# A change to a kernel

A Trainium2 kernel in raw Bass. Each change is traced through the code before it is run; then its result is given, and at the end why.

## The inputs

From the reference program:

~~~python
D_MODEL = 1024
BATCH = 1
SEQ = 512
DEPTH = 2
DEC_BATCH = 8
DEC_SEQ = 1
PAST_LEN = 512
PAGE_SIZE = 128
N_MIXERS = 2
N_HEADS = 16
HEAD_DIM = D_MODEL // N_HEADS
D_FF = 2816
CONV_WIDTH = 31
D_PLE = 256
Q_BLOCK = 128
RMS_EPS = 1e-6
LN_EPS = 1e-5
LOGIT_BIAS_INIT = -7.0
N_ATTN_LAYERS = (DEPTH + 1) // 2
N_CONV_LAYERS = DEPTH // 2
kernel_name = "stickbreaking_conformer_macaron_step"
~~~

The reference program's inputs, by name, type and shape:

~~~text
x_prompt: float32 [1, 512, 1024]
x_sample: float32 [8, 1, 1024]
cache_k: float32 [1, 40, 128, 16, 64]
cache_v: float32 [1, 40, 128, 16, 64]
state_conv: float32 [1, 8, 30, 1024]
page_table: int32 [8, 4]
p_prompt: float32 [2, 1, 512, 256]
p_sample: float32 [2, 8, 1, 256]
norm_ffn1: float32 [2, 1024]
ffn1_wg: float32 [2, 1024, 2816]
ffn1_wu: float32 [2, 1024, 2816]
ffn1_wd: float32 [2, 2816, 1024]
norm_mix: float32 [2, 1024]
attn_w_qkv: float32 [1, 1024, 3072]
attn_q_norm: float32 [1, 64]
attn_k_norm: float32 [1, 64]
attn_logit_bias: float32 [1, 16]
attn_w_o: float32 [1, 1024, 1024]
conv_w_in: float32 [1, 1024, 2048]
conv_w_dw: float32 [1, 31, 1024]
conv_b_dw: float32 [1, 1024]
conv_ln_g: float32 [1, 1024]
conv_ln_b: float32 [1, 1024]
conv_w_out: float32 [1, 1024, 1024]
norm_ffn2: float32 [2, 1024]
ffn2_wg: float32 [2, 1024, 2816]
ffn2_wu: float32 [2, 1024, 2816]
ffn2_wd: float32 [2, 2816, 1024]
norm_ple: float32 [2, 1024]
ple_w_gate: float32 [2, 1024, 1024]
ple_w_proj: float32 [2, 256, 1024]
~~~

## The kernel

This version passes the check below. Parts that the changes do not touch are left out, as marked.

~~~python
from collections import namedtuple
from contextlib import ExitStack
import concourse.bass as bass
from concourse import mybir
F32 = mybir.dt.float32
F32R = mybir.dt.float32r
BF16 = mybir.dt.bfloat16
I32 = mybir.dt.int32
ACT = mybir.ActivationFunctionType
ALU = mybir.AluOpType
AX = mybir.AxisListType
ds = bass.ds
P = 128
D = 1024
KD = D // P
# ... lines 16 to 18 left out
TP = 512
NT = TP // P
NS = 8
T = TP + NS
# ... lines 23 to 25 left out
NP = KD
PG = 4
UNITS = 5
# ... lines 29 to 52 left out
def build(nc, io):
    ctx = ExitStack()
    with ctx:
        def sb(name, shape, dt=F32):
            return ctx.enter_context(nc.sbuf_tensor(name, shape, dt))
        def sem(name):
            return ctx.enter_context(nc.semaphore(name))
# ... lines 60 to 63 left out
        square = sb("square", [P, 2, T])
        sumsq = sb("sumsq", [P, T])
# ... lines 66 to 71 left out
        ident = sb("ident", [P, P])
# ... lines 73 to 91 left out
        h_hi, h_lo = phase_memory(R1, ("h_hi", [P, KD, T], F32R), ("h_lo", [P, KD, T], F32R))
        x_tok, xs_tok, vec_rows, tap_rows, not_before, taps_j = phase_memory(
            RA, ("x_tok", [P, NT, D], F32), ("xs_tok", [NS, D], F32), ("vec_rows", [VECS, P], F32),
            ("tap_rows", [TAPS * KD // 2, 2, P], F32), ("not_before", [P, P], F32),
            ("taps_j", [P, 4, KD, GROUPS], F32))
        s_act2, wx_hi, s_sum = phase_memory(
            R1, ("s_act2", [P, 2, T], F32), ("wx_hi", [P, 3, BLK], F32R), ("s_sum", [P, 4, BLK], F32))
        wx_lo, wd_hi, wd_lo = phase_memory(
            2 * T * 4 + 7 * BLK * 4, ("wx_lo", [P, 3, BLK], F32R), ("wd_hi", [P, KD * P], F32R), ("wd_lo", [P, KD * P], F32R))
        a_hi, a_lo = phase_memory(RA, ("a_hi", [P, FP, T], F32R), ("a_lo", [P, FP, T], F32R))
# ... lines 102 to 104 left out
        (o_hi, o_lo, k_f, sg_p, sg_m, a_t, kc, vc, zs, runs, aw) = phase_memory(
            RA, ("o_hi", [P, KD, T], F32R), ("o_lo", [P, KD, T], F32R), ("k_f", [P, T], F32),
            ("sg_p", [P, UNITS, TP], F32), ("sg_m", [P, 4, TP], F32), ("a_t", [P, 2, 4, 3, P], F32),
            ("kc", [P, PG, D], F32), ("vc", [P, PG, D], F32),
            ("zs", [P, 2, PG, NH], F32), ("runs", [P, PG, NH], F32), ("aw", [P, 2, PG, Q], F32))
        q_all, = phase_memory(RA, ("q_all", [P, KD, T], F32))
        g_pad, g4, own_a, own_b = phase_memory(
            RA, ("g_pad", [P, 2, PAD + TP], F32), ("g4", [P, 2, 4, GW], F32), ("own_a", [P, 2, TP], F32), ("own_b", [P, 2, TP], F32))
        y, mean_4, diag4, st_rows, st = phase_memory(
            RH, ("y", [P, KD, T], F32), ("mean_4", [P, T], F32), ("diag4", [P, KD, 4, GROUPS, Q], F32),
            ("st_rows", [4 * PAD, 2, D], F32), ("st", [P, KD, NS, PAD], F32))
        g_last, cv_tok = phase_memory(RT, ("g_last", [P, KD, PAD + NS], F32), ("cv_tok", [PAD + NS, D], F32))
        c_hi, c_lo = phase_memory(RA, ("c_hi", [P, KD, T], F32R), ("c_lo", [P, KD, T], F32R))
        p_hi, p_lo, pp, out_tok, outs_tok = phase_memory(
            RA, ("p_hi", [P, KP, T], F32R), ("p_lo", [P, KP, T], F32R), ("pp", [P, KD, T], F32),
            ("out_tok", [P, 2, NT, P], F32), ("outs_tok", [NS, D], F32))
        ps = ctx.enter_context(nc.psum_tensor("ps", [P, 4, 2, 512], F32))
        s_gate2, s_up2 = s_all[:, 0:2, :], s_all[:, 2:4, :]
        in_s, in_w = s_all[:, :, :].rearrange("p a (b n) -> p (a b) n", b=2), w_raw1[:, :].rearrange("p (b n) -> p b n", b=8)
        h_sum = (in_s, in_s, in_w, in_s)
        k_raw, v_f, qk_r = s_up, s_act, s_prod
        k_tok = log_ms[:, 0:TP].rearrange("p (n f) -> p n f", n=NT)
# ... lines 127 to 133 stand in the diff
        diag_rows = nc.dram_tensor("diag_rows", (KD, P, 4 * GROUPS * Q), F32, kind="Internal").ap()
        g_rows = nc.dram_tensor("g_rows", (2, P, PAD + TP), F32, kind="Internal").ap()
        y_sum, d_sum, dev = sumsq, log_ms, s_prod
        q_rows = nc.dram_tensor("q_rows", (NS, D), F32, kind="Internal").ap()
        def halves(ap):
            return ap.rearrange("p (b n) -> p b n", b=2)
# ... lines 140 to 145 left out
        slab_lo = sem("slab_lo")
        slab_used = sem("slab_used")
        evac = sem("evac")
# ... lines 149 to 233 left out
        def load_slab(sp, n, j, src, kt):
            if not isinstance(n, int) or n:
                sp.wait_ge(slab_lo, n - 1)
            dst = w_raw[:, j, 0:kt * P].rearrange("p (k c) -> p k c", k=kt)
            sp.dma_start(dst, src).then_inc(slab_in[j], 16)
        def split_hi(act, n, half, j, cols=KD * P):
            act.wait_ge(slab_in[j], 16 * half + 16)
            if not isinstance(n, int) or n:
                act.wait_ge(slab_used, n - 1)
            act.activation(w_hi[:, j, 0:cols], w_raw[:, j, 0:cols], ACT.Copy).then_inc(slab_hi, 1)
        def split_lo(dve, n, j, cols=KD * P):
            dve.wait_ge(slab_hi, n + 1)
            dve.tensor_tensor(w_lo[:, j, 0:cols], w_raw[:, j, 0:cols], w_hi[:, j, 0:cols].bitcast(F32),
                              ALU.subtract).then_inc(slab_lo, 1)
# ... lines 248 to 258 left out
        def x_post_act(act, at_, layer, which, m, m2):
# ... lines 260 to 262 left out
            act.wait_ge(evac, at_["tile"] + m + 1)
            act.activation(h_hi[:, ds(m, 1), :].rearrange("p a t -> p (a t)"), xm, ACT.Copy,
                           scale=gain_col(layer, which, m)).then_inc(h_hi_ok, 1)
            act.activation(square[:, m2, :], xm, ACT.Square).then_inc(sq_ok, 1)
        def x_post_dve(dve, at_, layer, which, m):
            dve.wait_ge(h_hi_ok, at_["ht"] + m + 1)
            dve.scalar_tensor_tensor(h_lo[:, ds(m, 1), :].rearrange("p a t -> p (a t)"),
                                     x[:, ds(m, 1), :].rearrange("p a t -> p (a t)"), gain_col(layer, which, m),
                                     h_hi[:, ds(m, 1), :].rearrange("p a t -> p (a t)").bitcast(F32),
                                     ALU.mult, ALU.subtract).then_inc(h_lo_ok, 1)
        def x_add_pool(pool, at_, m, m2, first=False):
            pool.wait_ge(sq_ok, at_["xt"] + m + 1)
            if first:
                if at_["norm"]:
                    pool.wait_ge(stat_mm, at_["norm"])
                pool.tensor_copy(sumsq[:, :], square[:, m2, :]).then_inc(acc_ok, 1)
            else:
                pool.wait_ge(acc_ok, at_["xt"] + m)
                pool.tensor_tensor(sumsq[:, :], sumsq[:, :], square[:, m2, :], ALU.add).then_inc(acc_ok, 1)
# ... lines 282 to 287 left out
        def stat_act(act, a, s=3):
            act.preload_act_table_set(LOG_EXP)
            act.wait_ge(stat_mm, a["norm"] + 1)
            act.activation(halves(log_ms[:, :]), slot(s), ACT.Ln, scale=1.0 / D, bias=eps[:, 0:1]).then_inc(log_ok, 1)
            act.wait_ge(log_ok, a["norm"] + 1)
            act.activation(rms[:, :], log_ms[:, :], ACT.Exp, scale=-0.5).then_inc(rms_ok, 1)
        def scaled(dve, out, s, n):
            dve.wait_ge(slab_used, n + 1)
            dve.tensor_tensor(halves(out), slot(s), halves(rms[:, :]), ALU.mult).then_inc(evac, 1)
        def add_to_x(dve, s, n, m, factor):
            dve.wait_ge(slab_used, n + 1)
            xm = x[:, ds(m, 1), :].rearrange("p a (b n) -> p (a b) n", b=2)
            dve.scalar_tensor_tensor(xm, slot(s), factor, xm, ALU.mult, ALU.add).then_inc(evac, 1)
# ... lines 301 to 306 left out
        for part, pairs in enumerate(PARTS):
# ... lines 308 to 384 left out
        def up_load(sp, fi, u):
# ... lines 386 to 388 left out
            for n in range(2):
                if u == 0 and fi:
                    sp.wait_ge(slab_lo, n_in - 1 + n)
                elif u == 1 and fi == 2:
                    sp.wait_ge(h7_lo_ok, 12 * fi + 12)
                elif u == 1 and fi:
                    sp.wait_ge(slab_used, n_mix + 1)
# ... lines 396 to 402 left out
        def down_load(sp, fi, d):
# ... lines 404 to 415 left out
            sp.dma_start(down_raw(st).rearrange("p (k c) -> p k c", k=st.kt),
                         w[:, k0:k0 + st.kt, 2 * st.i * P:(2 * st.i + 2) * P]).then_inc(last_in[st.i] if st.part == LAST else down_in, 16)
# ... lines 418 to 434 left out
        def sums_dve(dve, fi, u, first, last):
            a11, a12, a21, a22 = (quarter(u % 2, b, o) for b in range(2) for o in range(2))
            s1, s3, s2, s4 = (s_sum[:, b, :].rearrange("p (k c) -> p k c", c=P) for b in range(4))
            for b, (out, one, two, op) in list(enumerate(((s1, a21, a22, ALU.add), (s3, a11, a21, ALU.subtract),
                                                          (s2, s1, a11, ALU.subtract), (s4, a12, s2, ALU.subtract))))[first:last]:
                if b == 0:
# ... lines 441 to 444 left out
                    elif fi:
                        dve.wait_ge(slab_used, at["up1", 1]["slab"] if fi == 2 else at["mixout", fi // 2]["slab"])
# ... lines 447 to 462 left out
        def mixed_act(act, fi, m):
# ... lines 464 to 471 left out
            else:
                act.wait_ge(evac, b["tile"] + m + 1)
            act.activation(st[:, 2 * n:2 * n + 2, :].rearrange("p b t -> p (b t)"), xm, ACT.Copy,
                           scale=gain_col(layer, 2 * second, m)).then_inc(h_in_ok, 1)
            def squared():
                if b["xt"] or m > 1:
                    act.wait_ge(acc_ok, b["xt"] + m - 1)
                act.activation(square[:, m % 2, :], xm, ACT.Square).then_inc(sq_ok, 1)
            act.wait_ge(h_in_ok, KD * fi + m + 1)
            if n == 0:
                act.activation(h7_hi[:, i, 0, :], st[:, 0, :], ACT.Copy).then_inc(h7_hi_ok, 1)
                squared()
            else:
                act.activation(h7_hi[:, i, 1:3, :], st[:, 2:4, :], ACT.Copy).then_inc(h7_hi_ok, 1)
                act.wait_ge(h_sum_ok, 16 * fi + 4 * i + 4)
                act.activation(h7_hi[:, i, 3:7, :], st[:, 4:8, :], ACT.Copy).then_inc(h7_hi_ok, 1)
                squared()
        def squares_dve(dve, fi, m):
            b = before_of(fi)
            dve.wait_ge(sq_ok, b["xt"] + m + 1)
            if m == 1:
                dve.wait_ge(stat_mm, b["norm"])
                dve.tensor_tensor(sumsq[:, :], square[:, 0, :], square[:, 1, :], ALU.add).then_inc(acc_ok, 2)
            elif m:
                dve.wait_ge(acc_ok, b["xt"] + m)
                dve.tensor_tensor(sumsq[:, :], sumsq[:, :], square[:, m % 2, :], ALU.add).then_inc(acc_ok, 1)
# ... lines 498 to 518 left out
        def up_hi(act, fi, u, r):
# ... lines 520 to 526 left out
            elif r in (0, 4) and n_in:
                act.wait_ge(slab_used, n_in - 1 + r // 4)
            act.activation(split_target(w_hi, wx_hi, r), split_source(u, r), ACT.Copy).then_inc(part_hi, 1)
# ... lines 530 to 533 left out
        def down_hi_act(act, fi, d):
# ... lines 535 to 545 left out
            act.activation(down_slot(w_hi, wd_hi, st), down_raw(st), ACT.Copy).then_inc(down_hi, 1)
# ... lines 547 to 551 left out
        def ffn_act(act, fi):
            layer, second = divmod(fi, 2)
            _, up, down = ffn_of(fi)
            def kept(st, p, n):
                act.wait_ge(part_mm, up_mm(fi, st.n, p))
                act.activation(block_of(st, n), bank_of(BANK[p - 1]), ACT.Copy).then_inc(kept_ok, 1)
# ... lines 558 to 575 left out
            for s, st in enumerate(PLAN):
                u, final = st.n, st.kind != "down" and st.n == len(UPS) - 1
                if st.kind != "down":
# ... lines 579 to 601 left out
                    if st.kind == "up":
                        act.wait_ge(prod_ok, up["hid"] + st.q + 1)
                        act.activation(a_hi[:, hidden_at(st), :], s_up2, ACT.Copy).then_inc(a_hi_ok, 1)
# ... lines 605 to 614 left out
        def ffn_add(dve, fi, st, n):
            dve.wait_ge(part_mm, down_mm(fi, st.n, n + 1))
            xm = halves(x[:, 2 * st.i + n, :])
            dve.scalar_tensor_tensor(xm, down_bank(st, n), 0.5, xm, ALU.mult, ALU.add).then_inc(
                evac if st.part == LAST else x_part, 1)
        def ffn_dve(dve, fi):
# ... lines 621 to 633 left out
            def whole_block(st):
# ... lines 635 to 638 left out
                dve.tensor_tensor(c, c, rms[:, :].unsqueeze(1).broadcast_to([P, 2, T]), ALU.mult).then_inc(scaled_ok, 1)
                if st.kind == "up":
                    dve.wait_ge(scaled_ok, scale_at(fi, st.n) + 1)
                    dve.wait_ge(act_fn, up["fn"] + st.q + 1)
                    dve.tensor_tensor(s_up2, s_act2[:, :, :], s_up2, ALU.mult).then_inc(prod_ok, 1)
# ... lines 644 to 708 left out
        def ffn_pe(pe, fi):
# ... lines 710 to 740 left out
            def down(st):
                d = st.n
                if d == 0:
                    pe.wait_ge(evac, up["tile"])
# ... lines 745 to 751 left out
                else:
                    pe.wait_ge(evac, down_tile + 2 * st.i - 2)
# ... lines 754 to 768 left out
            for s, st in enumerate(PLAN):
# ... lines 770 to 772 left out
                if s == 0:
                    if fi == 0:
                        pe.wait_ge(vec_ok, 4)
                    elif fi == 3:
                        pe.wait_ge(evac, at["mixout", 1]["tile"] + 4)
# ... lines 778 to 782 left out
                for p in range(4 if s == 0 else 0, 7):
# ... lines 784 to 793 left out
                    if s == 0 and p == 5:
                        pe.wait_ge(evac, up["tile"])
# ... lines 796 to 836 left out
        def load_pool(pool):
            pool.memset(ident[:, :], 0.0).then_inc(const_set, 1)
# ... lines 839 to 855 left out
            pool.tensor_copy(ident_b[:, :], ident[:, :]).then_inc(const_ok, 1)
            pool.tensor_copy(before_b[:, :], not_before[:, :]).then_inc(const_ok, 1)
            pool.tensor_tensor(head_at[:, :], ident[:, 0:NH], ident[:, Q:Q + NH], ALU.add).then_inc(const_ok, 1)
            for n in (2, 3):
                pool.wait_ge(const_ok, 6 + n)
                pool.tensor_tensor(head_at[:, :], head_at[:, :], ident[:, n * Q:n * Q + NH], ALU.add).then_inc(const_ok, 1)
# ... lines 862 to 865 left out
        def load_pe(pe):
            pe.wait_ge(const_ok, 1)
            pe.wait_ge(first_in[0], 32)
            def turned(m):
                if m >= 2:
                    pe.wait_ge(evac, m - 1)
                for n in range(NT):
                    pe.transpose(ps[:, m % 2, 0, n * P:(n + 1) * P], x_tok[:, n, m * P:(m + 1) * P], ident[:, :])
                pe.transpose(ps[:, m % 2, 1, 0:NS], xs_tok[:, m * P:(m + 1) * P], ident[0:NS, 0:NS]).then_inc(load_t, 1)
# ... lines 875 to 887 left out
        def load_dve(dve):
            def x_in(m):
                dve.wait_ge(load_t, m + 1)
                dve.tensor_copy(x[:, m, 0:TP], ps[:, m % 2, 0, :])
                dve.tensor_copy(x[:, m, TP:T], ps[:, m % 2, 1, 0:NS]).then_inc(evac, 1)
# ... lines 893 to 902 left out
            dve.tensor_scalar(minus_bias[:, :], ps[:, 2, 1, 0:NH], -1.0, None, ALU.mult).then_inc(vec_ok, 1)
            dve.tensor_scalar(qk_gain[:, 0:1], qk_gain[:, 0:1], HD ** -0.5, None, ALU.mult).then_inc(vec_ok, 1)
# ... lines 905 to 917 left out
        M = at["mix", 0]
        k_cache_in = [sem(f"k_cache_in{g}") for g in range(PG)]
        v_cache_in = [sem(f"v_cache_in{g}") for g in range(PG)]
        sq_qk = sem("sq_qk")
        head_mm = sem("head_mm")
        head_log = sem("head_log")
        head_r = sem("head_r")
        qk_ok = sem("qk_ok")
        qt_mm = sem("qt_mm")
# ... lines 927 to 932 stand in the diff
        vt_ok = sem("vt_ok")
        k_out = sem("k_out")
        v_out = sem("v_out")
        kq_ok = sem("kq_ok")
        kp_ok = sem("kp_ok")
        z_mm = sem("z_mm")
# ... lines 939 to 941 left out
        a_ok = sem("a_ok")
# ... lines 943 to 960 left out
        TURNED = UNITS + 1
        OS = TURNED + UNITS
# ... lines 963 to 967 left out
        cs_ps = ps[:, 0, 1, HALF:HALF + PG * NH]
        def on_gpsimd(b, g):
            return b == 0
        def kp_count(b, g):
            return PG if b else g + 1
# ... lines 973 to 976 left out
        def qkv_src(c, hp):
            return io["attn_w_qkv"][0].rearrange("(k p) f -> p k f", p=P)[:, :, ds(c * D + hp * P, P)]
        q_at = lambda m: (s_gate, s_up)[m % 2]
        r_at = lambda m: (s_act, s_prod)[m % 2]
        def attn_sp(sp):
# ... lines 982 to 984 left out
            def page_of(cache, dst, done, b, g):
                page = sp.value_load(pages[0:1, b * PG + g:b * PG + g + 1], min_val=0, max_val=cache.shape[1] - 1)
                rows = cache[0].rearrange("n p h d -> n p (h d)")[ds(page, 1), :, :]
                sp.dma_start(dst[:, g, :], rows.rearrange("a p f -> p (a f)")).then_inc(done[g], 16)
            def k_page(b, g):
                page_of(io["cache_k"], kc, k_cache_in, b, g)
            def v_page(b, g):
                page_of(io["cache_v"], vc, v_cache_in, b, g)
            def q_spread(b):
                sp.dma_start(q_bc, q_rows[b:b + 1, :].broadcast_to([P, D])).then_inc(q_bc_in, 16)
# ... lines 995 to 998 left out
            sp.wait_ge(first_in[3], 16)
            sp.wait_ge(part_mm, part_at(0, STEPS))
            for g in range(PG):
                k_page(0, g)
            for g in range(PG):
                v_page(0, g)
# ... lines 1005 to 1015 stand in the diff
                    sp.wait_ge(kq_ok, PG * b - kp_count(b - 1, PG - 1))
                q_spread(b)
                for g in range(PG):
                    sp.wait_ge(zs_ok, 5 * (b - 1) + g + 1)
                    k_page(b, g)
            for hp in range(NP):
# ... lines 1022 to 1025 left out
                if hp >= 2:
                    sp.wait_ge(sv_mm, hp - 1)
                    for g in range(PG):
# ... lines 1029 to 1037 left out
                elif hp + 2 == NS:
                    for g in range(PG):
                        sp.wait_ge(zs_ok, 5 * (NS - 1) + g + 1)
                        page_of(io["cache_v"], kc, k_cache_in, NS - 1, g)
        def attn_pe(pe):
            n0, t0 = M["slab"], M["tile"]
            def part(n, j, s, kts, wait_k=None):
                return products(pe, slot(s), j, 0, kts, h_hi, h_lo, 0, kts[0] == 0, kts[-1] == KD - 1, wait_k)
            def whole(n, j, wait_k=None):
                pe.wait_ge(slab_lo, n + 1)
                pe.wait_ge(evac, t0 - n0 + n - 1)
                part(n, j, j, range(KD), wait_k).then_inc(slab_used, 1)
            def head_sums(m, c, s):
                pe.wait_ge(sq_qk, m + 1)
                for b in range(2):
                    ins = pe.matmul(ps[:, s, b, 0:HALF], head_ones[:, :], square[:, c, b * HALF:(b + 1) * HALF],
                                    start=True, stop=True)
                ins.then_inc(head_mm, 1)
            whole(n0, 0, lambda k: pe.wait_ge(h_lo_ok, M["ht"] - KD + k + 1))
            pe.wait_ge(evac, t0)
            stat_pe(pe, M)
            whole(n0 + 1, 1)
            head_sums(0, 0, 2)
            whole(n0 + 2, 0)
            pe.wait_ge(rms_ok, M["norm"] + 1)
            head_sums(1, 1, 3)
            whole(n0 + 3, 1)
            pe.wait_ge(head_log, 1)
            head_sums(2, 0, 2)
            with pe.Fori(2, NP // 2) as half:
                for j in range(2):
                    m = 2 * half + j
                    whole(n0 + m, j)
                    pe.wait_ge(head_log, m - 2)
                    head_sums(m - 1, 1 - j, 3 - j)
            def transposed(src, s, done):
# ... lines 1074 to 1085 stand in the diff
                if hp:
                    pe.wait_ge(zw_ok, 4 * hp)
                else:
                    pe.wait_ge(head_log, NP + 1)
                pe.wait_ge(qk_ok, NP + hp + 1)
                transposed(k_f, 0, kt_mm)
            def v_turned(hp):
                pe.wait_ge(evac, t0 + NP + 2 * hp + 2)
                transposed(v_f, 1, vt_mm)
            def bank_free(hp, use):
# ... lines 1096 to 1101 left out
                if use_ < TURNED:
                    pe.wait_ge(sg_ok, UNITS * hp_ + min(use_, UNITS - 1) + 1)
                elif use_ < OS:
                    pe.wait_ge(at_ok, UNITS * hp_ + use_ - TURNED + 1)
# ... lines 1106 to 1109 left out
            def scores(hp, units):
                if units[0] == 0:
                    pe.wait_ge(qk_ok, NP + hp + 1)
                if hp == 0 and units[0] == 2:
                    pe.wait_ge(qt_ok, 2)
                for u in units:
                    bank_free(hp, u)
                for n in range(2):
                    for u in units:
                        for hd, i, c in UNIT[u][n:n + 1]:
                            r = slice(hd * HD, hd * HD + HD)
                            pe.matmul(bank(hp, u)[:, c:c + (i + 1) * P], q_all[r, hp, i * P:(i + 1) * P],
# ... lines 1122 to 1137 left out
            def turned(hp, u):
                pe.wait_ge(a_ok, UNITS * hp + u + 1)
# ... lines 1140 to 1145 left out
            def output_a(hp):
                pe.wait_ge(at_ok, UNITS * hp + 4)
# ... lines 1148 to 1155 left out
            def output_b(hp):
                pe.wait_ge(at_ok, UNITS * hp + 5)
# ... lines 1158 to 1162 left out
            def sample_values(b):
# ... lines 1164 to 1166 left out
                for g in range(PG):
                    if b < NS - 1:
                        pe.wait_ge(v_cache_in[g], 16 * b + 16)
                    else:
                        pe.wait_ge(k_cache_in[g], 16 * NS + 16)
                for c in range(2):
                    for g in range(PG):
                        ins = pe.matmul(sv_banks(b)[c][g * Q:(g + 1) * Q, :], aw[:, b % 2, g, :], v[:, g, c * TP:(c + 1) * TP],
# ... lines 1175 to 1186 left out
            def sample_sums(b):
# ... lines 1188 to 1191 left out
                pe.matmul(cs_ps[:, 0:(PG - 1) * NH], ones[:, :],
                          runs[:, 0:PG - 1, :].rearrange("p g c -> p (g c)"), start=False, stop=True).then_inc(cs_mm, 1)
            def chunk(hp, c):
                s = c // 4
                n = n0 + NP + 2 * hp + 2 + s
                if c % 4 == 0:
                    pe.wait_ge(slab_lo, n + 1)
                    pe.wait_ge(evac, t0 + NP + 2 * hp + 1 + s)
# ... lines 1200 to 1207 left out
                if hp + 1 < NP:
                    ins = part(n, s, s, range(c % 4 * 2, c % 4 * 2 + 2))
                    if c % 4 == 3:
                        ins.then_inc(slab_used, 1)
                else:
                    if c == 0:
# ... lines 1214 to 1225 stand in the diff
                scores(hp, (0, 1))
                scores(hp, (2, 3))
                v_turned(hp)
                scores_last(hp)
                chunk(hp, 0)
                chunk(hp, 1)
# ... lines 1232 to 1282 left out
        def attn_out_pe(pe):
            n0, t0 = at["mixout", 0]["slab"], at["mixout", 0]["tile"]
# ... lines 1285 to 1288 left out
            for m in range(2):
                products(pe, slot(m), m, 0, range(KD), o_hi, o_lo, 0, True, True, None, (1,)).then_inc(slab_used, 1)
            with pe.Fori(1, KD // 2) as half:
                for j in range(2):
                    m = 2 * half + j
                    pe.wait_ge(slab_lo, n0 + m + 1)
                    pe.wait_ge(evac, t0 + m - 1)
                    products(pe, slot(j), j, 0, range(KD), o_hi, o_lo, 0, True, True).then_inc(slab_used, 1)
        def attn_act(act, prev):
            n0, t0 = M["slab"], M["tile"]
            def squares(m, src, c, t):
                act.wait_ge(evac, t + 1)
                act.activation(square[:, c, :], src[:, :], ACT.Square).then_inc(sq_qk, 1)
            def factor(m, s, dst):
                if not isinstance(m, int) or m:
                    act.wait_ge(head_r, m)
                act.wait_ge(head_mm, m + 1)
# ... lines 1306 to 1311 stand in the diff
                if not isinstance(m, int) or m > 2:
                    if not isinstance(m, int) or m > 4:
                        act.wait_ge(qk_ok, m - 4)
                    factor(m - 3, 3 - j, r_at(1 - j))
            for j in range(2):
                hi_free(act, 0, j)
                split_hi(act, n0 + j, n0 // 2, j)
                prev(j)
            stat_act(act, M)
            for m in range(2, 6):
                q_step(m, m // 2, m % 2)
# ... lines 1323 to 1328 stand in the diff
                squares(NP + hp, k_raw, 0, t0 + NP + 2 * hp)
            def k_factor(hp):
                act.wait_ge(qk_ok, NP + hp)
# ... lines 1332 to 1341 stand in the diff
                act.wait_ge(kt_mm, hp + 1)
                act.activation(k_tok[:, :, :].rearrange("p n f -> p (n f)"), flat(0), ACT.Copy).then_inc(kt_ok, 1)
                act.activation(kvs_tok[:, 0, :], ps[0:NS, 0, 1, 0:P], ACT.Copy).then_inc(kt_ok, 1)
                act.wait_ge(kt_ok, 2 * hp + 2)
                act.dma_start(io["new_k_prompt"][0, 0].rearrange("(n p) h d -> p n (h d)", p=P)[:, :, ds(hp * P, P)],
                              k_tok[:, :, :]).then_inc(k_out, 16)
                act.dma_start(io["new_k_sample"][0].rearrange("b a h d -> b (a h d)")[:, ds(hp * P, P)],
                              kvs_tok[:, 0, :]).then_inc(k_out, 16)
            def v_tokens(hp):
# ... lines 1351 to 1355 left out
                act.activation(v_tok[hp % 2].rearrange("p n f -> p (n f)"), flat(1), ACT.Copy).then_inc(vt_ok, 1)
                act.activation(kvs_tok[:, 1, :], ps[0:NS, 1, 1, 0:P], ACT.Copy).then_inc(vt_ok, 1)
# ... lines 1358 to 1362 left out
            def sigmoids(hp, u):
                n = UNITS * hp + u
                act.wait_ge(z_mm, n + 1)
                if n >= 4:
                    act.wait_ge(a_ok, n - 3)
                if hp:
                    act.wait_ge(t_mm, n - UNITS + 1)
                spans = ((UNIT[u][0][0], 0, TP, u),) if u < 4 else ((0, 0, 2 * P, 4), (1, 2 * P, TP, 5))
# ... lines 1371 to 1378 left out
            def turned(hp, u):
                act.wait_ge(t_mm, UNITS * hp + u + 1)
# ... lines 1381 to 1383 left out
                if u < 4:
                    hd, i, c = UNIT[u][0]
                    dst = a_t[:, hd, :, i - 1, :]
                else:
                    dst, src = a_t[:, :, 0:2, 0, :], src.rearrange("p (e s) t -> p e s t", e=2)
                act.activation(dst, src, ACT.Copy).then_inc(at_ok, 1)
# ... lines 1390 to 1402 left out
                act.wait_ge(ls_ok, 3 * b + 2)
                act.activation(ls[:, :, :], ls[:, :, :], ACT.Ln, bias=1.0).then_inc(ls_ok, 1)
            def sample_hi(b):
                act.wait_ge(os_mm, b + 1)
                act.activation(sample_at(o_hi, b), os_at(b), ACT.Copy).then_inc(os_hi_ok, 1)
            k_squares(0)
# ... lines 1409 to 1415 stand in the diff
            def pair_out(hp):
                act.wait_ge(o_mm, hp + 1)
                act.activation(o_hi[:, ds(hp, 1), 0:TP].rearrange("p a t -> p (a t)"), bank(hp, OUT),
                               ACT.Copy).then_inc(o_hi_ok, 1)
            for hp in range(NP - 1):
                sigmoids(hp, 0)
# ... lines 1422 to 1465 left out
        def attn_dve(dve, prev_evac, prev_lo):
            n0, t0 = M["slab"], M["tile"]
            def normed(m, dst, src, factor, c):
                dve.wait_ge(head_r, m + 1)
                dve.scalar_tensor_tensor(dst, src[:, :], qk_gain[:, c:c + 1], factor[:, :],
                                         ALU.mult, ALU.mult).then_inc(qk_ok, 1)
            def q_normed(m, j):
                dve.wait_ge(evac, t0 + m + 1)
                normed(m, q_all[:, ds(m, 1), :].rearrange("p a t -> p (a t)"), q_at(j), r_at(j), 0)
            def q_step(m, j):
                if not isinstance(m, int) or m > 4:
                    dve.wait_ge(qk_ok, m - 3)
                elif m == 4:
                    dve.wait_ge(qk_ok, 1)
# ... lines 1480 to 1494 left out
            def k_evac(hp):
                dve.wait_ge(qk_ok, NP + hp)
# ... lines 1497 to 1501 left out
            def ready(hp):
                dve.wait_ge(evac, t0 + NP + 2 * hp + 1)
                if hp:
                    dve.wait_ge(z_mm, UNITS * hp)
# ... lines 1506 to 1514 left out
            def weights(hp, u):
# ... lines 1516 to 1518 left out
                dve.tensor_tensor(sg_p[:, u, 0:TP - 1], sg_p[:, u, 0:TP - 1], sg_m[:, n % 4, 1:TP],
                                  ALU.mult).then_inc(a_ok, 1)
            def page_scores(b, g):
                if on_gpsimd(b, g):
                    dve.wait_ge(kp_ok, kp_count(b, g))
                else:
                    dve.wait_ge(q_bc_in, 16 * b + 16)
                    dve.wait_ge(k_cache_in[g], 16 * b + 16)
                    dve.tensor_tensor(kc[:, g, :], kc[:, g, :], q_bc, ALU.mult).then_inc(kq_ok, 1)
                    dve.wait_ge(kq_ok, PG * b + g + 1 - kp_count(b, g))
# ... lines 1529 to 1533 left out
            def page_bias(b):
                z = zs[:, b % 2, :, :]
                dve.wait_ge(zs_ok, 5 * b + 4)
                dve.tensor_tensor(z, z, bias[:, :].unsqueeze(1).broadcast_to([P, PG, NH]), ALU.add).then_inc(zs_ok, 1)
# ... lines 1538 to 1552 left out
            def sample_own(b):
# ... lines 1554 to 1556 left out
                for c in range(2):
                    dve.tensor_tensor(own_heads[c].rearrange("p j (h d) -> p j h d", d=HD),
# ... lines 1559 to 1561 left out
                                      ALU.mult).then_inc(sv_ok, 1)
# ... lines 1563 to 1578 left out
            for hp in range(NP):
# ... lines 1580 to 1593 left out
                if more:
# ... lines 1595 to 1597 left out
                    if hp == 0:
                        for g in range(PG):
# ... lines 1600 to 1616 left out
                    sample_own(hp - 1)
                    sample_lo(hp - 2)
                    sample_lo(hp - 1)
                    pair_lo(hp)
                    sample_own(hp)
                    sample_lo(hp)
# ... lines 1623 to 1638 stand in the diff
        state_ok = sem("state_ok")
        g_ok = sem("g_ok")
        g4_in = [sem("g4_in0"), sem("g4_in1")]
        diag4_ok = sem("diag4_ok")
        diag_rows_in = sem("diag_rows_in")
        diag4_in = [sem(f"diag4_in{k}") for k in range(KD)]
# ... lines 1645 to 1664 left out
        def conv_sp(sp):
            n0 = C["slab"]
            def both(k):
                for c in range(2):
                    src = io["conv_w_in"][0].rearrange("(k p) f -> p k f", p=P)[:, :, ds(c * D + k * P, P)]
# ... lines 1670 to 1697 left out
        def conv_pe(pe):
            n0, t0 = C["slab"], C["tile"]
            def tile(k, c, wait_h=False):
                pe.wait_ge(slab_lo, n0 + 2 * k + c + 1)
                pe.wait_ge(evac, t0 + 2 * k + c - 1)
                wait_k = (lambda k: pe.wait_ge(h_lo_ok, C["ht"] - KD + k + 1)) if wait_h else None
                products(pe, slot(c), c, 0, range(KD), h_hi, h_lo, 0, True, True, wait_k).then_inc(slab_used, 1)
# ... lines 1705 to 1722 left out
            pe.wait_ge(evac, t0)
# ... lines 1724 to 1746 left out
            pe.wait_ge(evac, t0 + 2 * KD)
# ... lines 1748 to 1760 left out
        CO = at["mixout", 1]
        def conv_out_sp(sp):
            w = io["conv_w_out"][0]
            for s in range(4):
                sp.wait_ge(slab_lo, CO["slab"] + s - 1)
# ... lines 1766 to 1769 left out
        def conv_out_pe(pe):
            n0, t0 = CO["slab"], CO["tile"]
# ... lines 1772 to 1775 left out
            for s in range(3):
                pe.wait_ge(slab_lo, n0 + s + 1)
# ... lines 1778 to 1781 left out
                ins.then_inc(slab_used, 1)
            pe.wait_ge(slab_lo, n0 + 4)
            pe.wait_ge(c_lo_ok, KD)
            for m in range(4):
                for kk in range(2):
                    ins = add(3, kk, m)
                ins.then_inc(early_mm if m < 3 else slab_used, 1)
            for m in range(4, KD):
                pe.wait_ge(slab_lo, n0 + m + 1)
                pe.wait_ge(evac, t0 + (m - 3 if m < 6 else m - 1))
                products(pe, slot(m % 2), m % 2, 0, range(KD), c_hi, c_lo, 0, True, True).then_inc(slab_used, 1)
# ... lines 1793 to 1806 left out
        def conv_out_dve(dve):
            n0 = CO["slab"]
            def add(m):
                if m < 3:
                    dve.wait_ge(early_mm, m + 1)
                else:
                    dve.wait_ge(slab_used, n0 + m + 1)
                s = m if m < 4 else m % 2
                xm = halves(x[:, m, :])
                dve.tensor_tensor(xm, slot(s), xm, ALU.add).then_inc(evac, 1)
# ... lines 1817 to 1832 left out
        def conv_act(act, prev):
# ... lines 1834 to 1838 left out
            def sigmoid(k):
                act.wait_ge(evac, C["tile"] + 2 * k + 2)
# ... lines 1841 to 1845 left out
            def squared(k):
# ... lines 1847 to 1849 left out
                act.activation(square[:, k % 2, :], dev[:, :], ACT.Square).then_inc(ysq_ok, 1)
# ... lines 1851 to 1861 left out
            act.activation(cv_tok[:, :], ps[0:PAD + NS, 0, :, :].rearrange("p b t -> p (b t)"), ACT.Copy).then_inc(tail_ok, 1)
# ... lines 1863 to 1870 left out
            for k in range(KD):
# ... lines 1872 to 1875 left out
                act.activation(c_hi[:, k, :], y[:, k, :], ACT.Copy).then_inc(c_hi_ok, 1)
        def conv_dve(dve, prev_evac, prev_lo):
            n0, t0 = C["slab"], C["tile"]
# ... lines 1879 to 1891 left out
            def state_sum():
                dve.wait_ge(state_ok, 3)
                dve.tensor_tensor(st[:, :, :, :], st[:, :, :, :],
                                  taps[:, 0:PAD * KD].rearrange("p (w k) -> p k w", k=KD).unsqueeze(2).broadcast_to(
                                      [P, KD, NS, PAD]), ALU.mult).then_inc(st_prod, 1)
                dve.wait_ge(st_prod, 1)
                dve.tensor_reduce(y[:, :, TP:T], st[:, :, :, :], AX.X, ALU.add).then_inc(ys_ok, 1)
# ... lines 1899 to 1903 left out
            def gated(k):
# ... lines 1905 to 1907 left out
                dve.tensor_tensor(g_pad[:, k % 2, PAD:PAD + TP], s_up[:, 0:TP], s_act[:, 0:TP], ALU.mult).then_inc(g_ok, 1)
                dve.tensor_tensor(g_last[:, k, :], s_up[:, TP - PAD:T], s_act[:, TP - PAD:T], ALU.mult).then_inc(g_ok, 1)
# ... lines 1910 to 1928 left out
            def finish(k):
# ... lines 1930 to 1938 left out
                dve.tensor_tensor(y[:, k, 0:TP], own_a[:, k % 2, :], own_b[:, k % 2, :], ALU.add).then_inc(y_ok, 1)
# ... lines 1940 to 1945 left out
            for k in range(1, KD):
# ... lines 1947 to 1958 left out
                if k == 5:
                    dve.wait_ge(ln_mm, 1)
                    dve.tensor_scalar(halves(mean_4[:, :]), slot(2), 2.0 / D, None, ALU.mult).then_inc(mean_4_ok, 1)
# ... lines 1962 to 1970 left out
            dve.scalar_tensor_tensor(halves(dev[:, :]), slot(2), 1.0 / D, halves(mean_4[:, :]),
                                     ALU.mult, ALU.subtract).then_inc(off_ok, 1)
            def centred(k):
# ... lines 1974 to 1976 left out
                if k < 5:
                    yk = halves(y[:, k, :])
                    dve.scalar_tensor_tensor(yk, slot(2), 1.0 / D, yk, ALU.mult, ALU.subtract).then_inc(yc_ok, 1)
# ... lines 1980 to 1986 left out
            dve.scalar_tensor_tensor(halves(s_gate[:, :]), slot(1), 1.0 / D, halves(s_act[:, :]),
                                     ALU.mult, ALU.subtract).then_inc(off_ok, 1)
            dve.tensor_scalar(halves(dev[:, :]), slot(2), 1.0 / D, None, ALU.mult).then_inc(mean_ok, 1)
# ... lines 1990 to 1992 left out
            for k in range(KD):
                dve.wait_ge(yc_ok, k + 1)
                dve.scalar_tensor_tensor(y[:, k, :], y[:, k, :], -1.0, s_up[:, :], ALU.mult, ALU.mult).then_inc(yn_ok, 1)
# ... lines 1996 to 2005 left out
        def diags_pool(pool):
            n0 = at["up1", 1]["slab"]
            pool.wait_ge(slab_used, n0)
# ... lines 2009 to 2012 left out
            pool.tensor_tensor(ident4[:, :], ident[:, 0:Q], ident[:, Q:2 * Q], ALU.add).then_inc(ident4_ok, 1)
            for g in (2, 3):
                pool.wait_ge(ident4_ok, g - 1)
                pool.tensor_tensor(ident4[:, :], ident4[:, :], ident[:, g * Q:(g + 1) * Q], ALU.add).then_inc(ident4_ok, 1)
            pool.wait_ge(ident4_ok, 3)
            pool.wait_ge(tap4_in, 64)
        def diag_pool(pool, k):
            if k:
                pool.wait_ge(diag_rows_in, 16 * k)
            pool.tensor_tensor(diag_made[:, :, :, :], ident4[:, :].unsqueeze(1).unsqueeze(1).broadcast_to([P, 4, GROUPS, Q]),
                               tap4[:, :, k, :].unsqueeze(3).broadcast_to([P, 4, GROUPS, Q]), ALU.mult).then_inc(diag4_ok, 1)
            pool.wait_ge(diag4_ok, k + 1)
            pool.dma_start(diag_rows[k], diag_made[:, :, :, :].rearrange("p g i c -> p (g i c)")).then_inc(diag_rows_in, 16)
        def conv_sums_pool(pool):
# ... lines 2027 to 2036 left out
            def add_d(k):
                pool.wait_ge(ysq_ok, k + 1)
                if k == 0:
                    pool.wait_ge(rms_ok, C["norm"] + 1)
                    pool.tensor_copy(d_sum[:, :], square[:, 0, :]).then_inc(d_sum_ok, 1)
                else:
                    pool.wait_ge(d_sum_ok, k)
                    pool.tensor_tensor(d_sum[:, :], d_sum[:, :], square[:, k % 2, :], ALU.add).then_inc(d_sum_ok, 1)
# ... lines 2045 to 2062 left out
        def ple_sp(sp, a, layer):
            n0 = a["slab"]
            for g in range(2):
                src = io["ple_w_proj"][layer].rearrange("(k p) f -> p k f", p=P)[:, :, g * 4 * P:(g + 1) * 4 * P]
                raw_free(sp, 2 * layer + 1, g)
                sp.wait_ge(slab_lo, n0 + g - 1)
# ... lines 2069 to 2080 left out
        def ple_pe(pe, a, layer):
            n0, t0 = a["slab"], a["tile"]
            pe.wait_ge(p_in, 32 * (layer + 1))
            pe.wait_ge(evac, t0 - 2)
            for k in range(KP):
                for n in range(NT):
                    pe.transpose(ps[:, 2 + k, 0, n * P:(n + 1) * P], p_tok[:, n, k * P:(k + 1) * P], ident[:, :])
                pe.transpose(ps[:, 2 + k, 1, 0:NS], ps_tok[:, k * P:(k + 1) * P], ident[0:NS, 0:NS]).then_inc(p_t, 1)
# ... lines 2089 to 2164 left out
        def ple_dve(dve, a, layer, prev_evac, prev_lo):
            n0, t0 = a["slab"], a["tile"]
# ... lines 2167 to 2229 left out
        after = {}
# ... lines 2231 to 2296 left out
~~~

## The check

Each version is built for the chip and then run in the instruction-level simulator with its race detector on. The run must end, and the outputs must be finite and agree with the reference within bounds. A version can fail by a data race, a semaphore race, a deadlock, NaN or inf, wrong values, a read of memory that it has not written, or a refusal by the build. The simulator fills memory that was never written with NaN and refuses most reads of bytes that still belong to an earlier tile.

## Change 1, to the kernel above

~~~diff
--- before.py
+++ after.py
@@ -127,7 +127,7 @@
         v_tok = (s_gate[:, 0:TP].rearrange("p (n f) -> p n f", n=NT), sumsq[:, 0:TP].rearrange("p (n f) -> p n f", n=NT))
         kvs_tok = ps_tok[:, :].rearrange("p (c f) -> p c f", c=2)
         q_bc = p_tok[:, :, :].rearrange("p n f -> p (n f)")
-        q_row = (square[0:NS, 1, 0:TP], sumsq[0:NS, 0:TP])
+        q_row = (a_t[0:NS, 0, 0:2, :, :].rearrange("p a b t -> p (a b t)")[:, 0:TP], sumsq[0:NS, 0:TP])
         own_heads = (w_raw[:, :, D:D + 2 * P], square[:, 1, 0:TP].rearrange("p (j f) -> p j f", j=2))
         ls, sps = (w_raw[:, j, D + 2 * P:D + 2 * P + PG * NH].rearrange("p (g c) -> p g c", g=PG) for j in range(2))
         taps_rows = nc.dram_tensor("taps_rows", (P, 4 * KD * GROUPS), F32, kind="Internal").ap()
@@ -927,6 +927,8 @@
         qt_ok = sem("qt_ok")
         q_rows_in = sem("q_rows_in")
         q_bc_in = sem("q_bc_in")
+        q_half_in = sem("q_half_in")
+        q_half_rows = sem("q_half_rows")
         kt_mm = sem("kt_mm")
         vt_mm = sem("vt_mm")
         kt_ok = sem("kt_ok")
@@ -1005,11 +1007,11 @@
             for hp in range(2):
                 for c in range(2):
                     kv(hp, c)
-            for c in range(2):
-                sp.wait_ge(qt_ok, c + 1)
-                sp.dma_start(q_rows[:, c * TP:(c + 1) * TP], q_row[c]).then_inc(q_rows_in, 16)
-            sp.wait_ge(q_rows_in, 32)
-            q_spread(0)
+            sp.wait_ge(qt_ok, 2)
+            sp.dma_start(q_rows[:, TP:D], q_row[1]).then_inc(q_rows_in, 16)
+            sp.wait_ge(q_rows_in, 16)
+            sp.wait_ge(q_half_rows, 16)
+            sp.dma_start(q_bc[:, TP:D], q_rows[0:1, TP:D].broadcast_to([P, D - TP])).then_inc(q_bc_in, 16)
             def next_keys(b):
                 sp.wait_ge(kp_ok, kp_count(b - 1, PG - 1))
                 if b > 1:
@@ -1074,12 +1076,11 @@
                 for n in range(NT):
                     pe.transpose(ps[:, s, 0, n * P:(n + 1) * P], src[:, n * P:(n + 1) * P], ident[:, :])
                 pe.transpose(ps[0:NS, s, 1, 0:P], src[:, TP:T], ident[:, :]).then_inc(done, 1)
-            def q_turned():
-                pe.wait_ge(qk_ok, NP)
-                for c in range(2):
-                    for k in range(4):
-                        ins = pe.transpose(ps[0:NS, 3, c, k * P:(k + 1) * P], q_all[:, 4 * c + k, TP:T], ident[:, :])
-                    ins.then_inc(qt_mm, 1)
+            def q_turned(c):
+                pe.wait_ge(qk_ok, NP // 2 * (c + 1))
+                for k in range(4):
+                    ins = pe.transpose(ps[0:NS, 3, c, k * P:(k + 1) * P], q_all[:, 4 * c + k, TP:T], ident[:, :])
+                ins.then_inc(qt_mm, 1)
             def k_sums(hp):
                 head_sums(NP + hp, 0, 0)
             def k_turned(hp):
@@ -1214,12 +1215,17 @@
                         pe.wait_ge(o_lo_ok, hp)
                     products(pe, slot(s), s, 0, range(c % 4 * 2, min(c % 4 * 2 + 2, KD - 1)), o_hi, o_lo, 0,
                              c % 4 == 0, False, None, (0,))
-            whole(n0 + NP, 0)
+            pe.wait_ge(slab_lo, n0 + NP + 1)
+            pe.wait_ge(evac, t0 + NP - 1)
+            part(n0 + NP, 0, 0, range(KD // 2))
             pe.wait_ge(head_log, NP - 2)
+            q_turned(0)
+            part(n0 + NP, 0, 0, range(KD // 2, KD)).then_inc(slab_used, 1)
+            pe.wait_ge(qt_ok, 1)
             head_sums(NP - 1, 1, 3)
             whole(n0 + NP + 1, 1)
             k_sums(0)
-            q_turned()
+            q_turned(1)
             k_turned(0)
             pe.wait_ge(const_ok, 10)
             for hp in range(NP - 1):
@@ -1306,6 +1312,9 @@
                 act.activation(halves(log_ms[:, :]), slot(s), ACT.Ln, scale=1.0 / HD, bias=eps[:, 0:1]).then_inc(head_log, 1)
                 act.wait_ge(head_log, m + 1)
                 act.activation(dst[:, :], log_ms[:, :], ACT.Exp, scale=-0.5).then_inc(head_r, 1)
+            def q_copied(c):
+                act.wait_ge(qt_mm, c + 1)
+                act.activation(q_row[c], ps[0:NS, 3, c, :], ACT.Copy).then_inc(qt_ok, 1)
             def q_step(m, half, j):
                 split_hi(act, n0 + m, n0 // 2 + half, j)
                 squares(m - 2, q_at(j), j, t0 + m - 2)
@@ -1323,6 +1332,9 @@
             with act.Fori(3, NP // 2 + 1) as half:
                 for j in range(2):
                     q_step(2 * half + j, half, j)
+            q_copied(0)
+            act.wait_ge(qt_ok, 1)
+            act.dma_start(q_rows[:, 0:TP], q_row[0]).then_inc(q_half_rows, 16)
             act.wait_ge(qk_ok, NP - 2)
             factor(NP - 1, 3, s_prod)
             def k_squares(hp):
@@ -1332,10 +1344,6 @@
                 if hp:
                     act.wait_ge(k_out, 32 * hp)
                 factor(NP + hp, 0, qk_r)
-            def q_copied():
-                for c in range(2):
-                    act.wait_ge(qt_mm, c + 1)
-                    act.activation(q_row[c], ps[0:NS, 3, c, :], ACT.Copy).then_inc(qt_ok, 1)
             def k_tokens(hp):
                 if hp:
                     act.wait_ge(k_out, 32 * hp)
@@ -1409,7 +1417,8 @@
             split_hi(act, n0 + NP + 2, (n0 + NP) // 2 + 1, 0)
             k_factor(0)
             act.preload_act_table_set(SIGMOIDS)
-            q_copied()
+            q_copied(1)
+            act.wait_ge(q_half_rows, 16)
             k_tokens(0)
             def next_v(hp):
                 split_hi(act, n0 + NP + 2 * hp + 3, (n0 + NP) // 2 + hp + 1, 1)
@@ -1623,16 +1632,15 @@
         def attn_pool(pool):
             pool.wait_ge(part_mm, part_at(0, STEPS))
             pool.memset(aw[:, :, :, :], 0.0).then_inc(aw_set, 1)
-            for b in range(NS):
-                if not on_gpsimd(b, PG - 1):
-                    continue
-                pool.wait_ge(q_bc_in, 16 * b + 16)
-                if b:
-                    pool.wait_ge(a_ok, UNITS * b)
-                for g in range(PG):
-                    if on_gpsimd(b, g):
-                        pool.wait_ge(k_cache_in[g], 16 * b + 16)
-                        pool.tensor_tensor(kc[:, g, :], kc[:, g, :], q_bc, ALU.mult).then_inc(kp_ok, 1)
+            pool.wait_ge(q_half_rows, 16)
+            pool.dma_start(q_bc[:, 0:TP], q_rows[0:1, 0:TP].broadcast_to([P, TP])).then_inc(q_half_in, 16)
+            pool.wait_ge(q_half_in, 16)
+            for g in range(PG):
+                pool.wait_ge(k_cache_in[g], 16)
+                pool.tensor_tensor(kc[:, g, 0:TP], kc[:, g, 0:TP], q_bc[:, 0:TP], ALU.mult)
+            pool.wait_ge(q_bc_in, 16)
+            for g in range(PG):
+                pool.tensor_tensor(kc[:, g, TP:D], kc[:, g, TP:D], q_bc[:, TP:D], ALU.mult).then_inc(kp_ok, 1)
         C = at["mix", 1]
         state_in = sem("state_in")
         state_mm = sem("state_mm")
~~~

### Trace

1. Hunks in order.
 - `q_row[0]` moves from `square` row 1 to the first 512 floats of `a_t[0:NS, 0, 0:2]`; `q_row[1]` stays in `sumsq`.
 - Two semaphores are added: `q_half_in`, `q_half_rows`.
 - SP stores only the right half of `q_rows` and loads only the right half of `q_bc`.
 - `q_turned` takes a half `c`.
 - PE splits slab n0+8 in two, with `q_turned(0)` between.
 - ACT's `q_copied` takes `c`; copy 0 and its store come before `factor(NP - 1, ...)`, copy 1 stays before `k_tokens(0)` and gains a wait.
 - Pool loads the left half of `q_bc` itself and multiplies `kc` in halves.

2. Is the new `q_row[0]` a legal view? `a_t` is [P,2,4,3,128]; the index 0 leaves [8,2,3,128], contiguous at 768 elements, cut to 512. The ACT output is [8,512] and `ps[0:NS, 3, c, :]` is [8,512]. Both start at partition 0. Legal.

3. Are those bytes live? In RA, `o_hi` and `o_lo` take 16640 bytes each, `k_f` 2080, `sg_p` 10240, `sg_m` 8192, so `a_t` begins at 53792. `q_all` covers 0 to 16640, with no overlap. The FFN's `h7_hi` is read by PE matmuls, and ACT writes only after `act.wait_ge(qt_mm, c + 1)`, a later PE instruction; the Trainium skill states that MATMULs complete in program order. The next printed writer of `a_t` is `turned` on ACT, after `act.wait_ge(q_half_rows, 16)` in front of `k_tokens(0)`. That wait closes the DMA's read.

4. Does `q_turned(0)` find slot 3 free? The last earlier use is in the PE loop at m=6: `head_sums(5, 1, 3)`. ACT's `factor(5, 3, ...)` comes in `q_step(8)` (j=0, slot 3-0). `pe.wait_ge(head_log, NP - 2)` is 6, so logs 0 to 5 are done and slot 3 has been read. `factor(6)` uses slot 2, another bank. No collision there.

5. Its data: `pe.wait_ge(qk_ok, NP // 2 * (c + 1))` gives 4 for c=0. `qk_ok` rises once for each normalised q tile in order, so tiles 0 to 3 of `q_all` are ready, exactly `4 * 0 + k`. For c=1 the value is 8 and tiles 4 to 7 are ready.

6. Does a transpose amid an open accumulation damage slot 0? `part` passes start as `kts[0] == 0` and stop as `kts[-1] == KD - 1`: range(0,4) is True/False, range(4,8) False/True. The transposes write bank (3,0), while the open groups are in slot 0's two banks. A `first_mm` clears bits only in its own bank, so the sums survive. The entry waits `slab_lo` n0+9 and `evac` t0+7 equal those of `whole(n0 + 8, 0)`.

7. The second use of slot 3: `head_sums(7, 1, 3)` overwrites both its banks. `pe.wait_ge(qt_ok, 1)` stands before it, incremented by ACT's copy of bank (3,0). Then `factor(7)` reads slot 3, DVE normalises tile 7, `qk_ok` becomes 8, and only then does `q_turned(1)` write bank (3,1). Ordered. `scores` still waits `qt_ok` 2 at units 2, 3.

8. Can PE, ACT and DVE wait in a ring? ACT runs `q_step` for m=6,7,8,9. At m=9: `split_hi` of n0+9 needs `slab_used` n0+8, which means slabs up to n0+7; `squares(7)` needs `evac` t0+8, which is tile 7; `factor(6)` needs `head_mm` 7, from the PE loop at m=7. None needs the completion of slab n0+8. ACT therefore reaches `q_copied(0)`, PE gives `qt_mm` 1 after `head_log` 6 and `qk_ok` 4, ACT gives `qt_ok` 1, PE goes on, and `factor(7)` gets `head_mm` 8. ACT's wait `qk_ok` 6 needs tile 5's factor, already made. DVE's `q_step` body is left out; from its printed waits, nothing asks for slab n0+8 ahead of tile 3's normalisation. No ring appears.

9. ACT to DRAM: `act.wait_ge(qt_ok, 1)` precedes the DMA, so the copy is complete rather than merely issued. The store fills `q_rows[:, 0:TP]` and ends at `q_half_rows` 16, awaited by SP, Pool and ACT; there is a single increment of 16, so no ambiguity.

10. SP: `qt_ok` 2, store of columns 512 to 1023, `q_rows_in` 16, `q_half_rows` 16, then the right-half broadcast with `q_bc_in` +16. Later `q_spread(b)` reads whole rows; SP has by then awaited both halves. Counts for b≥1 stay `16 * b + 16`. The loads `kv(0..1, 0..1)` before this wait do not depend on it.

11. A removed value: `q_rows_in` now tops out at 16. No printed line waits for 32, but `v_tokens` (lines 1351 to 1355), which reuses `sumsq` as `v_tok[1]`, is left out. A wait for 32 there would hang; it cannot be decided from the printed lines.

12. Pool: it waits `q_half_rows` 16, loads `q_bc[:, 0:TP]`, and waits `q_half_in` 16 before reading. Left products of g=0..3 each wait `k_cache_in[g]` 16. After `q_bc_in` 16, the right products increment `kp_ok` 1 to 4. Operands are SBUF, two inputs, no PSUM: legal. The old loop's `a_ok` wait served only b>0, which `on_gpsimd` never allows.

13. Does `kp_ok` cover the left products, which increment nothing? DVE waits `kp_ok` g+1, then reads all of `kc[:, g, :]`. The Trainium skill warns that Q7 cores do not wait for each other between Pool instructions, yet each core works through its queue in FIFO order, and an instruction completes only when all eight cores have drained. A completed right product therefore has every left product behind it. No Pool product here reads another's output.

14. Next reuse of `q_bc`: `next_keys(1)` waits `kp_ok` 4 before `q_spread(1)`. By then Pool has awaited `q_half_in` and `q_bc_in` and finished all eight products. Write after read and write after write are both ordered. `k_page(1, g)` waits `zs_ok`, as before.

15. Was `q_bc` (`p_tok`) in use by something older when the earlier Pool DMA lands? The printed reader is `ple_pe`, which comes later; any earlier use would be in lines left out. The two added semaphores cannot be totalled either, since many declarations are omitted.

16. Weighing: no fault was found in the printed lines. The riskiest new access is slot 3's bank 0, transposed into mid-slab and then overwritten by `head_sums(7)`; `pe.wait_ge(head_log, NP - 2)` and `pe.wait_ge(qt_ok, 1)` close it on either side. Next is the unsignalled Pool left half, closed by FIFO order and the later `kp_ok`. Residual risk is a hidden wait on `q_rows_in`, or a stricter ordering rule for Pool. The forecast is that the version passes.

Verdict before the run: it passes the check (chance of passing: 77 in 100).

### Result

The version passed the check. It also gave the right result on a Trainium2 chip.

## Why change 1 passed

A near version failed with a semaphore race:

~~~text
SemaphoreRace: SP (I-386) increments semaphore 181:q_rows_in from 16 to 32 and is not ordered after Pool (I-2067)'s wait for it >= 16, which can be met by Activation (I-3165) (incremented it to 16) and also by this update: on hardware the wait may pass after either.
~~~

From that version to this one:

~~~diff
--- before.py
+++ after.py
@@ -929,4 +929,5 @@
         q_bc_in = sem("q_bc_in")
         q_half_in = sem("q_half_in")
+        q_half_rows = sem("q_half_rows")
         kt_mm = sem("kt_mm")
         vt_mm = sem("vt_mm")
@@ -1009,5 +1010,6 @@
             sp.wait_ge(qt_ok, 2)
             sp.dma_start(q_rows[:, TP:D], q_row[1]).then_inc(q_rows_in, 16)
-            sp.wait_ge(q_rows_in, 32)
+            sp.wait_ge(q_rows_in, 16)
+            sp.wait_ge(q_half_rows, 16)
             sp.dma_start(q_bc[:, TP:D], q_rows[0:1, TP:D].broadcast_to([P, D - TP])).then_inc(q_bc_in, 16)
             def next_keys(b):
@@ -1333,5 +1335,5 @@
             q_copied(0)
             act.wait_ge(qt_ok, 1)
-            act.dma_start(q_rows[:, 0:TP], q_row[0]).then_inc(q_rows_in, 16)
+            act.dma_start(q_rows[:, 0:TP], q_row[0]).then_inc(q_half_rows, 16)
             act.wait_ge(qk_ok, NP - 2)
             factor(NP - 1, 3, s_prod)
@@ -1417,5 +1419,5 @@
             act.preload_act_table_set(SIGMOIDS)
             q_copied(1)
-            act.wait_ge(q_rows_in, 16)
+            act.wait_ge(q_half_rows, 16)
             k_tokens(0)
             def next_v(hp):
@@ -1631,5 +1633,5 @@
             pool.wait_ge(part_mm, part_at(0, STEPS))
             pool.memset(aw[:, :, :, :], 0.0).then_inc(aw_set, 1)
-            pool.wait_ge(q_rows_in, 16)
+            pool.wait_ge(q_half_rows, 16)
             pool.dma_start(q_bc[:, 0:TP], q_rows[0:1, 0:TP].broadcast_to([P, TP])).then_inc(q_half_in, 16)
             pool.wait_ge(q_half_in, 16)
~~~

The weak place is the left half of `q_rows`: two DMAs, from different queues, fill the two halves. ACT stores columns 0 to 511 after `qt_ok` 1, SP stores the rest after `qt_ok` 2, and nothing makes SP's store wait for the landing of ACT's store.

In the near version both stores incremented `q_rows_in`. Pool's `pool.wait_ge(q_rows_in, 16)` could be met by either, which is what the message names: Activation's increment to 16, and SP's. Pool could then broadcast a left half not yet in DRAM; ACT's wait before `k_tokens(0)` had the same weakness over `a_t`. The Trainium skill's DMA page states the rule too: two DMAs in flight on one semaphore can fill each other's count, so a wait for one of them alone needs a semaphore of its own.

Here `.then_inc(q_half_rows, 16)` is that semaphore's only printed increment, so 16 means ACT's store alone. SP waits `q_rows_in` 16 and `q_half_rows` 16 separately; Pool and ACT wait `q_half_rows`. The original kernel shared `q_rows_in` safely: SP issued both stores and its printed wait was for 32, the full total.

The trace in hindsight. Step 9 decided it: `q_half_rows` has "a single increment of 16, so no ambiguity". Step 10 adds SP's separate waits. Recounted: `a_t` begins 53792 bytes into RA; `head_log` 6 covers `factor(5, 3, ...)`; `kp_ok` reaches 4 before `q_spread(1)`. Step 16 named slot 3 the riskiest access and did not weigh a shared count, on which the near version broke. Step 11 left open a hidden wait for `q_rows_in` 32, and step 15 older users of `q_bc` and the semaphore total; the run ended and was clean, so none of these fails the check. Steps 8 and 11 rest partly on left-out lines. Step 13's unsignalled left products passed the race detector, and the chip run gave right values.

To carry over. When a transfer is split between two issuing queues, check whether any wait for part of a shared count can be met by the other queue's DMA; give each DMA its own semaphore where a reader needs only one half.
